# A change to a kernel

A Trainium2 kernel in Tile. Each change is traced through the code before it is run; then its result is given, and at the end why.

## The inputs

From the reference program:

~~~python
D_MODEL = 1024
BATCH = 1
SEQ = 512
DEPTH = 1
MEM_LEN = 256
HEAD_DIM = 64
ATTN_WIDTH = D_MODEL // 2
N_Q_HEADS = ATTN_WIDTH // HEAD_DIM
N_KV_HEADS = N_Q_HEADS // 4
Q_PER_KV = N_Q_HEADS // N_KV_HEADS
WINDOW = 128
BLOCK = 128
CONV_CH = D_MODEL // 4
CONV_WIDTH = 31
MEM_WIDTH = D_MODEL // 4
N_MEM_HEADS = MEM_WIDTH // HEAD_DIM
MIX_WIDTH = ATTN_WIDTH + CONV_CH + MEM_WIDTH
ROPE_THETA = 500000.0
ROPE_DIM = HEAD_DIM // 4
D_FF = 256 * math.ceil(8 * D_MODEL / 3 / 256)
EPS = 1e-6
Q_COLS = N_Q_HEADS * HEAD_DIM
KV_COLS = N_KV_HEADS * HEAD_DIM
GLU_COLS = 2 * CONV_CH
MQ_COLS = N_MEM_HEADS * HEAD_DIM
IN_COLS = Q_COLS + 2 * KV_COLS + GLU_COLS + MQ_COLS
SPLITS = [Q_COLS, Q_COLS + KV_COLS, Q_COLS + 2 * KV_COLS, Q_COLS + 2 * KV_COLS + GLU_COLS]
DEPTH_2 = 2
N_MIXERS = 2
N_HEADS = 16
N_KV_HEADS_2 = 4
GROUP = N_HEADS // N_KV_HEADS_2
IDX_HEADS = 8
IDX_DIM = 64
TOPK_MAX = 256
Q_BLOCK = 128
ROPE_THETA_2 = 10000.0
CONV_WIDTH_2 = 3
NORM_EPS = 1e-6
def setup_inputs(seed=0):
    out = dict(first_inputs(seed))
    for name, value in second_inputs(seed + 1).items():
        if name != "x":
            out[name + "_2"] = value
    return out
def setup_inputs(seed=0):
    import zlib
    import numpy as np
    out = dict(_drawn_inputs(seed))
    spreads = {}
    factors = {'g_q': 7.972,
     'g_k': 7.877,
     'sinks': 64.0,
     'b_dw': 3.859,
     'g_conv_ln': 2.918,
     'b_conv_ln': 8.0,
     'g_mem': 8.0,
     'g_mq': 8.0,
     'g_mk': 8.0,
     'norm1_g_2': 4.602,
     'norm2_g_2': 7.299,
     'attn_q_norm_g_2': 8.0,
     'attn_k_norm_g_2': 8.0,
     'idx_k_ln_g_2': 8.0,
     'idx_k_ln_b_2': 8.0}
    for name, (base, spread) in spreads.items():
        noise = np.random.default_rng([zlib.crc32(name.encode()), seed]).standard_normal(out[name].shape)
        drawn = base * np.exp(spread * noise) if base else spread * noise
        out[name] = __import__('jax').numpy.asarray(drawn.astype(out[name].dtype))
    for name, factor in factors.items():
        out[name] = (out[name] * factor).astype(out[name].dtype)
    return out
~~~

## The kernel

This version passes the check below.

~~~python
from contextlib import ExitStack
import concourse.bass as bass
import concourse.tile as tile
from concourse import mybir
F32 = mybir.dt.float32
F32R = mybir.dt.float32r
I32 = mybir.dt.int32
AF = mybir.ActivationFunctionType
OP = mybir.AluOpType
AX = mybir.AxisListType
P = 128
T = 512
NB = 4
D = 1024
KD = 8
DFF = 2816
KF = 22
MEM = 256
HD = 64
GROUPS = ((0, 8), (8, 8), (16, 6))
EPS = 1e-6
NEG = -1e30
TAKEN = -3e38
TOPK = 128
NBUF = 19
AH = 1
AD = 2
WPRI = 0
NRAW = 6
NW = 5
HT = T // 2
HALVES = (slice(0, HT), slice(HT, T))
INV_FREQ_1 = [1.0, 0.1939227432012558, 0.03760603070259094, 0.007292664609849453, 0.0014142135623842478,
              0.00027424818836152554, 5.3182957344688475e-05, 1.0313385246263351e-05]
INV_FREQ_2 = [1.0, 0.7498942017555237, 0.5623413324356079, 0.4216965138912201, 0.3162277638912201,
              0.23713737726211548, 0.17782793939113617, 0.1333521455526352, 0.10000000149011612,
              0.0749894231557846, 0.05623413249850273, 0.04216964915394783, 0.03162277489900589,
              0.023713737726211548, 0.017782794311642647, 0.013335213996469975, 0.009999999776482582,
              0.007498942315578461, 0.005623413249850273, 0.0042169648222625256, 0.003162277629598975,
              0.0023713738191872835, 0.0017782794311642647, 0.0013335214462131262, 0.0010000000474974513,
              0.0007498941849917173, 0.000562341301701963, 0.0004216965171508491, 0.0003162277571391314,
              0.00023713737027719617, 0.00017782794020604342, 0.0001333521504420787]
NF1, NF2 = 8, 32
NF = NF1 + NF2
MAGIC = 12582912.0
INV_2PI = 0.15915494309189535
PI2_A = 6.28125
PI2_B = 0.0019350051879882812
PI2_C = 3.0199159819e-07
HALF_PI = 1.5707963267948966
PI_IN = 3.1415925
VEC = {}
_n = 0
for _name, _w in (
    ("g_ffn1", 8), ("g_mix", 8), ("g_mem", 8), ("g_ffn2", 8), ("norm1", 16), ("norm2", 16), ("ada_b", 96),
    ("b_dw", 2), ("g_ln", 2), ("b_ln", 2), ("w_dw", 62), ("conv_w", 24), ("gq_rest", 1), ("gk_rest", 1), ("g_mq", 1),
    ("g_mk", 1), ("gq", 16), ("gk", 16), ("gq2", 64), ("gk2", 64), ("gi", 64), ("bi", 64), ("sinks", 8),
):
    VEC[_name] = (_n, _n + _w)
    _n += _w
NVEC = _n
NCONST = 128 + 256 + NF
def body(tc, io, out, upto=None):
    nc = tc.nc
    ctx = ExitStack()
    with ctx:
        def pool(name, **kw):
            return ctx.enter_context(tc.tile_pool(name=name, **kw))
        one = pool("one", bufs=1)
        wp = pool("wp", bufs=1)
        yp = pool("yp", bufs=8)
        bp = pool("bp", bufs=NBUF)
        sp = pool("sp", bufs=1)
        pp = pool("pp", bufs=1, space=bass.MemoryType.PSUM)
        def btile(shape=(P, T), dt=F32, name="b"):
            return bp.tile(list(shape), dt, tag="b", name=name, bufs=NBUF)
        def ytile(shape=(P, NB, T), dt=F32R, name="y"):
            return yp.tile(list(shape), dt, tag="y", name=name, bufs=8)
        def small(w, name, bufs=4, dt=F32):
            return sp.tile([P, w], dt, tag=name, name=name, bufs=bufs)
        def acc(shape=(P, T), name="acc"):
            return pp.tile(list(shape), F32, tag="acc", name=name, bufs=4)
        def aux(shape=(P, T), name="aux"):
            return pp.tile(list(shape), F32, tag="aux", name=name, bufs=4)
        act = nc.scalar.activation
        tt = nc.vector.tensor_tensor
        ts = nc.vector.tensor_scalar
        stt = nc.vector.scalar_tensor_tensor
        mm = nc.tensor.matmul
        const = one.tile([P, NCONST], F32, name="const")
        vec = one.tile([P, NVEC], F32, name="vec")
        posi = one.tile([P, 2 * NB], I32, name="posi")
        nc.sync.dma_start(out=vec, in_=io["vec"])
        x = [one.tile([P, T], F32, name=f"x{k}") for k in range(KD)]
        ident = const[:, 0:128]
        band = const[:, 128:384]
        causal = const[:, 256:384]
        invf = const[:, 384:384 + NF]
        ones = one.tile([P, 1], F32, name="ones")
        nc.vector.memset(ones, 1.0)
        mhalf = one.tile([P, 64], F32, name="mhalf")
        nc.gpsimd.memset(mhalf, -0.5)
        def V(name, i=None, n=1):
            a, b = VEC[name]
            return vec[:, a:b] if i is None else vec[:, a + i:a + i + n]
        def split_hi(hi, src, scale=None, bias=None):
            if bias is not None:
                act(hi, src, AF.Identity, bias=bias)
            elif scale is not None:
                act(hi, src, AF.Copy, scale=scale)
            else:
                act(hi, src, AF.Copy)
        def split_lo(lo, src, hi, scale=None, bias=None):
            h = hi.bitcast(F32)
            if bias is not None:
                stt(out=lo, in0=src, scalar=bias, in1=h, op0=OP.add, op1=OP.subtract)
            elif scale is not None:
                stt(out=lo, in0=src, scalar=scale, in1=h, op0=OP.mult, op1=OP.subtract)
            else:
                tt(lo, src, h, op=OP.subtract)
        def split(hi, lo, src, **kw):
            split_hi(hi, src, **kw)
            split_lo(lo, src, hi, **kw)
        def weights(ap, n=1024, pool_lo=False):
            with tc.high_priority(offset=WPRI):
                return weights_(ap, n, pool_lo)
        def weights_(ap, n, pool_lo):
            raw = wp.tile([P, 1024], F32, tag="raw", name="raw", bufs=NRAW)
            hi = wp.tile([P, 1024], F32R, tag="whi", name="whi", bufs=NW)
            lo = wp.tile([P, 1024], F32R, tag="wlo", name="wlo", bufs=NW)
            nc.sync.dma_start(out=raw[:, 0:n], in_=ap)
            split_hi(hi[:, 0:n], raw[:, 0:n])
            if pool_lo:
                nc.gpsimd.tensor_tensor(lo[:, 0:n], raw[:, 0:n], hi[:, 0:n].bitcast(F32), op=OP.subtract)
            else:
                split_lo(lo[:, 0:n], raw[:, 0:n], hi[:, 0:n])
            return hi, lo
        def mm3(o, ah, al, bh, bl, first, last):
            mm(o, ah, bh, start=first, stop=False)
            mm(o, ah, bl, start=False, stop=False)
            mm(o, al, bh, start=False, stop=last)
        def rsqrt(dst, var, n):
            nc.gpsimd.tensor_tensor(dst, var, mhalf[:, 0:n], op=OP.pow)
        def bc(ap, shape, axis):
            return ap.unsqueeze(axis).to_broadcast(list(shape))
        class Pair:
            def __init__(self, hi, lo):
                self.hi, self.lo = hi, lo
        class Chunks:
            def __init__(self, n=KD, name="h"):
                self.t = [(ytile(name=name + "hi"), ytile(name=name + "lo")) for _ in range(n // NB)]
            def hi(self, k):
                return self.t[k // NB][0][:, k % NB, :]
            def lo(self, k):
                return self.t[k // NB][1][:, k % NB, :]
        def feat_part(o, w, h, n, c, order=None):
            hi, lo = w
            order = order or range(n)
            for i, k in enumerate(order):
                r = slice(k * P, (k + 1) * P)
                mm3(o[:, c], hi[:, r], lo[:, r], h.hi(k)[:, c], h.lo(k)[:, c], i == 0, i == n - 1)
        def feat(ap, h, n=KD, halves=False, w=None, order=None):
            w = w or weights(ap, n * P)
            o = acc()
            for c in HALVES if halves else (slice(0, T),):
                feat_part(o, w, h, n, c, order)
            return o
        def toks(aps, h, cols, nb=NB, halves=False, pool_lo=False):
            o = [acc() for _ in range(nb)]
            aps = [aps[i] for i in range(4)]
            ws = [None] * 4
            for bs in (range(0, 2), range(2, 4)) if halves else (range(nb),):
                for i, ap in enumerate(aps):
                    if ws[i] is None:
                        ws[i] = weights(ap, pool_lo=pool_lo)
                    hi, lo = ws[i]
                    for j in range(2):
                        k = 2 * i + j
                        c = slice(j * cols, (j + 1) * cols)
                        for b in bs:
                            r = slice(b * P, (b + 1) * P)
                            mm(o[b][:, 0:cols], h.hi(k)[:, r], hi[:, c], start=(k == 0), stop=False)
                            mm(o[b][:, 0:cols], h.lo(k)[:, r], hi[:, c], start=False, stop=False)
                            mm(o[b][:, 0:cols], h.hi(k)[:, r], lo[:, c], start=False, stop=(k == KD - 1))
            return o
        class Norm:
            def __init__(self, g, shift=None, src=None, nt=T):
                self.g, self.shift, self.nt = g, shift, nt
                self.src = src or x
                self.ss = self.h = self.R = None
            def alloc(self):
                if self.h is None:
                    self.h = Chunks()
            def squares(self, m, c):
                if self.ss is None:
                    self.ss = btile(name="ss")
                    self.r = small(NB, "rstd")
                if m == 0:
                    act(self.ss[:, c], self.src[m][:, c], AF.Square)
                else:
                    sq = btile(name="sq")
                    act(sq[:, c], self.src[m][:, c], AF.Square)
                    tt(self.ss[:, c], self.ss[:, c], sq[:, c], op=OP.add)
            def chunk(self, m, c):
                if self.shift is None:
                    self.alloc()
                    split(self.h.hi(m)[:, c], self.h.lo(m)[:, c], self.src[m][:, c], scale=self.g[:, m:m + 1])
                else:
                    self.squares(m, c)
            def rstd(self, c):
                b0, b1 = c.start // P, c.stop // P
                s = aux([P, NB], name="ssum")
                for b in range(b0, b1):
                    mm(s[:, b:b + 1], self.ss[:, b * P:(b + 1) * P], ones, start=(b == b0), stop=(b == b1 - 1))
                v = small(NB, "var")
                ts(v[:, b0:b1], s[:, b0:b1], 1.0 / D, EPS, op0=OP.mult, op1=OP.add)
                rsqrt(self.r[:, b0:b1], v[:, b0:b1], b1 - b0)
            def wide(self, c):
                rb = aux(name="rb")
                for b in range(c.start // P, c.stop // P):
                    nc.tensor.transpose(rb[:, b * P:(b + 1) * P], self.r[:, b:b + 1].to_broadcast([P, P]), ident)
                return rb
            def late(self, wide=True):
                c = slice(0, self.nt)
                for m in range(KD):
                    self.squares(m, c)
                self.rstd(c)
                if wide:
                    self.R = btile(name="R")
                    act(self.R, self.wide(c), AF.Copy)
            def finish(self, c):
                if self.shift is None:
                    return
                self.rstd(c)
                rb = self.wide(c)
                self.alloc()
                for m in range(KD):
                    t = btile(name="nt")
                    stt(out=t[:, c], in0=self.src[m][:, c], scalar=self.g[:, m:m + 1], in1=rb[:, c], op0=OP.mult, op1=OP.mult)
                    split(self.h.hi(m)[:, c], self.h.lo(m)[:, c], t[:, c], bias=self.shift[:, m:m + 1])
        crow = one.tile([P, D], F32, name="crow")
        mod = [one.tile([P, 48], F32, name=f"mod{i}") for i in range(2)]
        gm = [[one.tile([P, KD], F32, name=f"gm{i}{j}") for j in range(2)] for i in range(2)]
        def ada_steps():
            for i in range(2):
                for s in range(6):
                    for m in range(KD):
                        raw = wp.tile([P, 1024], F32, tag="raw", name="raw", bufs=NRAW)
                        nc.sync.dma_start(out=raw, in_=io["ada_w"][i, s * KD + m])
                        nc.vector.tensor_tensor_reduce(out=raw, in0=raw, in1=crow, scale=1.0, scalar=0.0, op0=OP.mult,
                                                       op1=OP.add, accum_out=mod[i][:, s * KD + m:s * KD + m + 1])
                        if m == KD - 1:
                            c = slice(s * KD, (s + 1) * KD)
                            tt(mod[i][:, c], mod[i][:, c], V("ada_b", i * 48 + s * KD, KD), op=OP.add)
                            if s in (1, 4):
                                j, nm = (0, "norm1") if s == 1 else (1, "norm2")
                                stt(out=gm[i][j], in0=mod[i][:, c], scalar=1.0, in1=V(nm, i * KD, KD),
                                    op0=OP.add, op1=OP.mult)
                        yield
        ada = ada_steps()
        def ada_go(n):
            for _ in range(n):
                if next(ada, "end") == "end":
                    return
        def mod_part(i, s):
            return mod[i][:, s * KD:(s + 1) * KD]
        def project(wpieces, n, src, coef, nxt, order=None):
            s = [coef if isinstance(coef, float) else coef[:, m:m + 1] for m in range(KD)]
            def update(m, o, c):
                stt(out=x[m][:, c], in0=o[:, c], scalar=s[m], in1=x[m][:, c], op0=OP.mult, op1=OP.add)
                if nxt is not None:
                    nxt.chunk(m, c)
            full = slice(0, T)
            for m in range(KD // 2):
                update(m, feat(wpieces[m], src, n, order=order), full)
            ws = [weights(wpieces[m], n * P) for m in range(KD // 2, KD)]
            for c in HALVES:
                for w, m in zip(ws, range(KD // 2, KD)):
                    o = acc()
                    feat_part(o, w, src, n, c)
                    update(m, o, c)
                if nxt is not None:
                    nxt.finish(c)
        def ffn(norm, wg, wu, wd, coef, nxt, ada_n=0, ada_from=0, w0=None, side={}):
            h = norm.h
            for gi, (k0, n) in enumerate(GROUPS):
                hid = Chunks(name="hid")
                for m in range(k0, k0 + n):
                    gp = feat(wg[m], h, halves=(m == 0), w=w0 if m == 0 else None)
                    up = feat(wu[m], h, halves=True) if m == 0 else None
                    if m == 0 and norm.shift is None:
                        norm.late()
                    R = norm.R
                    s = btile(name="s")
                    if R is not None:
                        tt(s, gp, R, op=OP.mult)
                        act(s, s, AF.Silu)
                    else:
                        act(s, gp, AF.Silu)
                    if m:
                        up = feat(wu[m], h)
                    if R is not None:
                        tt(s, s, R, op=OP.mult)
                    tt(s, s, up, op=OP.mult)
                    split(hid.hi(m - k0), hid.lo(m - k0), s)
                    if m >= ada_from:
                        ada_go(ada_n)
                    if m in side:
                        side[m]()
                pieces = [wd[m, :, k0 * P:(k0 + n) * P] for m in range(KD)]
                if gi < len(GROUPS) - 1:
                    for m in range(KD):
                        o = feat(pieces[m], hid, n)
                        stt(out=x[m], in0=o, scalar=coef if isinstance(coef, float) else coef[:, m:m + 1], in1=x[m],
                            op0=OP.mult, op1=OP.add)
                elif nxt is not None:
                    project(pieces, n, hid, coef, nxt)
                else:
                    for m in range(KD):
                        w = weights(pieces[m], n * P)
                        for c in HALVES if m == KD - 1 else (slice(0, T),):
                            o = acc()
                            feat_part(o, w, hid, n, c)
                            stt(out=x[m][:, c], in0=o[:, c], scalar=coef[:, m:m + 1], in1=x[m][:, c], op0=OP.mult, op1=OP.add)
                            nc.sync.dma_start(out=out[m * P:(m + 1) * P, c], in_=x[m][:, c])
        def out_proj(w, y, coef, nxt, order=None):
            project([w[m] for m in range(KD)], KD, y, coef, nxt, order)
        cosb = one.tile([P, NB, NF], F32, name="cosb")
        sinb = one.tile([P, NB, NF], F32, name="sinb")
        t1q = [one.tile([P, NB, NF1], F32, name=f"t1q{i}") for i in range(4)]
        t1k = [one.tile([P, NB, NF1], F32, name=f"t1k{i}") for i in range(4)]
        tabs = {n: (one.tile([P, NB, HD], F32, name=f"C{n}"), one.tile([P, NB, HD], F32, name=f"S{n}")) for n in "qki"}
        def tables():
            posf = small(2 * NB, "posf", 1)
            nc.vector.tensor_copy(posf, posi)
            sh = [P, NB, NF]
            w = NB * NF
            ang = btile(name="ang")[:, 0:w].rearrange("p (b f) -> p b f", b=NB)
            tt(ang[:, :, 0:NF1], bc(posf[:, 0:NB], [P, NB, NF1], 2), bc(invf[:, 0:NF1], [P, NB, NF1], 1), op=OP.mult)
            tt(ang[:, :, NF1:NF], bc(posf[:, NB:2 * NB], [P, NB, NF2], 2), bc(invf[:, NF1:NF], [P, NB, NF2], 1), op=OP.mult)
            for dst, turn in ((sinb, 0.0), (cosb, 0.25)):
                k = btile(name="turns")[:, 0:w].rearrange("p (b f) -> p b f", b=NB)
                r = btile(name="red")[:, 0:w].rearrange("p (b f) -> p b f", b=NB)
                ts(k, ang, INV_2PI, turn, op0=OP.mult, op1=OP.add)
                ts(k, k, MAGIC, None, op0=OP.add)
                ts(k, k, MAGIC, None, op0=OP.subtract)
                stt(out=r, in0=k, scalar=-PI2_A, in1=ang, op0=OP.mult, op1=OP.add)
                stt(out=r, in0=k, scalar=-PI2_B, in1=r, op0=OP.mult, op1=OP.add)
                stt(out=r, in0=k, scalar=-PI2_C, in1=r, op0=OP.mult, op1=OP.add)
                if turn:
                    ts(r, r, HALF_PI, None, op0=OP.add)
                ts(r, r, PI_IN, -PI_IN, op0=OP.min, op1=OP.max)
                act(dst, r, AF.Sin)
            s1 = [P, NB, NF1]
            for tab, g in ((t1q, "gq"), (t1k, "gk")):
                ga, gb = bc(V(g, 0, 8), s1, 1), bc(V(g, 8, 8), s1, 1)
                tt(tab[0], cosb[:, :, 0:NF1], ga, op=OP.mult)
                tt(tab[1], sinb[:, :, 0:NF1], gb, op=OP.mult)
                tt(tab[2], cosb[:, :, 0:NF1], gb, op=OP.mult)
                tt(tab[3], sinb[:, :, 0:NF1], ga, op=OP.mult)
            s2 = [P, NB, NF2]
            c2, s2v = cosb[:, :, NF1:NF], sinb[:, :, NF1:NF]
            for n, g in (("q", "gq2"), ("k", "gk2")):
                ct, st = tabs[n]
                ga, gb = bc(V(g, 0, 32), s2, 1), bc(V(g, 32, 32), s2, 1)
                tt(ct[:, :, 0:32], c2, ga, op=OP.mult)
                tt(ct[:, :, 32:64], c2, gb, op=OP.mult)
                ts(st[:, :, 32:64], s2v, -1.0, None, op0=OP.mult)
                tt(st[:, :, 0:32], st[:, :, 32:64], gb, op=OP.mult)
                tt(st[:, :, 32:64], s2v, ga, op=OP.mult)
            ct, st = tabs["i"]
            nc.vector.tensor_copy(ct[:, :, 0:32], c2)
            nc.vector.tensor_copy(ct[:, :, 32:64], c2)
            ts(st[:, :, 0:32], s2v, -1.0, None, op0=OP.mult)
            nc.vector.tensor_copy(st[:, :, 32:64], s2v)
        def rope16(q, nh, tab):
            sh = [P, NB, nh, NF1]
            v = q.rearrange("p b (h d) -> p b h d", d=HD)
            a, c = v[:, :, :, 0:8], v[:, :, :, 8:16]
            n = NB * nh * NF1
            t = [btile(name="rp")[:, 0:n].rearrange("p (b h f) -> p b h f", b=NB, h=nh) for i in range(4)]
            w = [bc(tab[i], sh, 2) for i in range(4)]
            nc.gpsimd.tensor_tensor(t[0], a, w[0], op=OP.mult)
            nc.gpsimd.tensor_tensor(t[1], c, w[1], op=OP.mult)
            tt(t[2], c, w[2], op=OP.mult)
            tt(t[3], a, w[3], op=OP.mult)
            tt(a, t[0], t[1], op=OP.subtract)
            tt(c, t[2], t[3], op=OP.add)
        def rope64(dst, q, nh, tab, b, mult=None):
            ct, st = tab
            v = q.rearrange("p (h d) -> p h d", d=HD)
            o = dst.rearrange("p (h d) -> p h d", d=HD)
            t = btile(name="rt")[:, 0:nh * HD].rearrange("p (h d) -> p h d", d=HD)
            sh = [P, nh, 32]
            nc.gpsimd.tensor_tensor(t[:, :, 0:32], v[:, :, 32:64], bc(st[:, b, 0:32], sh, 1), op=OP.mult)
            nc.gpsimd.tensor_tensor(t[:, :, 32:64], v[:, :, 0:32], bc(st[:, b, 32:64], sh, 1), op=OP.mult)
            (mult or nc.vector).tensor_tensor(o, v, bc(ct[:, b, :], [P, nh, HD], 1), op=OP.mult)
            tt(o, o, t, op=OP.add)
        def head_squares(v, src, nh, scale=None):
            sq = btile(name="hsq")[:, 0:nh * HD]
            if scale is None:
                act(sq, src, AF.Square)
            else:
                act(sq, src, AF.Square, scale=scale)
            nc.vector.tensor_reduce(v, sq.rearrange("p (h d) -> p h d", d=HD), axis=AX.X, op=OP.add)
        def head_rstd(r, v):
            ts(v, v, 1.0 / HD, EPS, op0=OP.mult, op1=OP.add)
            act(r, v, AF.Sqrt)
            nc.vector.reciprocal(r, r)
            tt(v, v, r, op=OP.mult)
            tt(v, v, r, op=OP.mult)
            ts(v, v, -0.5, 1.5, op0=OP.mult, op1=OP.add)
            tt(r, r, v, op=OP.mult)
        def scale_heads(dst, src, r, nh):
            tt(dst.rearrange("p (h d) -> p h d", d=HD), src.rearrange("p (h d) -> p h d", d=HD),
               bc(r, [P, nh, HD], 2), op=OP.mult)
        def transposes(src, n, name="tp"):
            o = aux([P, NB, P], name=name)
            for i in range(n):
                nc.tensor.transpose(o[:, i, :], src[i], ident)
            return o
        def twice(dst, src, n, r=None):
            o = dst.rearrange("p (h t d) -> p h t d", t=2, d=HD)
            v = src.rearrange("p (h d) -> p h d", d=HD).unsqueeze(2).to_broadcast([P, n, 2, HD])
            if r is None:
                nc.vector.tensor_copy(o, v)
            else:
                tt(o, v, r.unsqueeze(2).unsqueeze(3).to_broadcast([P, n, 2, HD]), op=OP.mult)
        def split_twice(hi, lo, src, n, **kw):
            sh = [P, n, 2, HD]
            v = src.rearrange("p (h d) -> p h d", d=HD).unsqueeze(2).to_broadcast(sh)
            hv = hi.rearrange("p (h t d) -> p h t d", t=2, d=HD)
            lv = lo.rearrange("p (h t d) -> p h t d", t=2, d=HD)
            split_hi(hv, v, **kw)
            for i in range(n):
                split_lo(lv[:, i], v[:, i], hv[:, i], **kw)
        class Attend:
            def __init__(self, heads, qt, kget, nk, mask, sc, negsink, vget, dst, whole=False, act_heads=2):
                self.whole, self.act_heads = whole, act_heads
                self.a = heads, qt, kget, nk, mask, sc, negsink, vget, dst
            def scores(self):
                heads, qt, kget, nk, mask, sc, negsink, vget, dst = self.a
                per = 4 if nk <= 2 * P else 2
                sb = [wp.tile([P, 1024], F32, tag="raw", name="S", bufs=NRAW) for _ in range(4 // per)]
                self.S = S = [sb[i // per][:, (i % per) * nk:(i % per + 1) * nk] for i in range(4)]
                self.src = list(S)
                hp = 2 if nk <= 2 * P else 1
                sets = [[0, 2], [1, 3]] if hp == 2 else [[i] for i in range(4)]
                mx = small(4, "mx", 6)
                for g0 in range(0, len(sets), 2):
                    two = sets[g0:g0 + 2]
                    os = [acc([P, T], name="S") for _ in two]
                    for e in range(hp):
                        c = slice(e * nk, (e + 1) * nk)
                        for step in range(3):
                            for g, o in zip(two, os):
                                qh, ql = qt(heads[g[e]])
                                kh, kl = kget(heads[g[e]])
                                mm(o[:, c], (qh, qh, ql)[step], (kh, kl, kh)[step], start=(e == 0 and step == 0),
                                   stop=(e == hp - 1 and step == 2), skip_group_check=True)
                        for g, o in zip(two, os):
                            i = g[e]
                            if mask is not None:
                                nc.vector.tensor_tensor_reduce(out=S[i], in0=o[:, c], in1=mask, scale=1.0, scalar=TAKEN,
                                                               op0=OP.add, op1=OP.max, accum_out=mx[:, i:i + 1])
                            else:
                                nc.vector.tensor_reduce(mx[:, i:i + 1], o[:, c], axis=AX.X, op=OP.max)
                                self.src[i] = o[:, c]
                self.negm = negm = small(4, "negm", 6)
                stt(out=negm, in0=mx, scalar=-1.0, in1=sc, op0=OP.mult, op1=OP.mult)
                if negsink is not None:
                    tt(negm, negm, negsink, op=OP.min)
            def weigh(self):
                heads, qt, kget, nk, mask, sc, negsink, vget, dst = self.a
                S, negm = self.S, self.negm
                den = small(4, "den", 6)
                for i in range(4):
                    act(S[i], self.src[i], AF.Exp, scale=sc[:, i:i + 1], bias=negm[:, i:i + 1], accum_out=den[:, i:i + 1])
                if negsink is not None:
                    e = small(4, "es", 6)
                    tt(e, negm, negsink, op=OP.subtract)
                    act(e, e, AF.Exp)
                    tt(den, den, e, op=OP.add)
                rec = small(4, "rec", 6)
                nc.vector.reciprocal(rec, den)
                for i in range(4):
                    if i < self.act_heads:
                        act(S[i], S[i], AF.Copy, scale=rec[:, i:i + 1])
                    else:
                        ts(S[i], S[i], rec[:, i:i + 1], None, op0=OP.mult)
            def apply(self):
                heads, qt, kget, nk, mask, sc, negsink, vget, dst = self.a
                S = self.S
                nkb = nk // P
                y = aux(name="y")
                for j0 in range(0, nkb, 2):
                    if self.whole:
                        w = wp.tile([P, 2, T], F32, tag="wlo", name="pt", bufs=NW)
                    else:
                        hi = wp.tile([P, 2, T], F32R, tag="whi", name="pthi", bufs=NW)
                        lo = wp.tile([P, 2, T], F32R, tag="wlo", name="ptlo", bufs=NW)
                    for j in range(j0, min(j0 + 2, nkb)):
                        pt = transposes([S[i][:, j * P:(j + 1) * P] for i in range(4)], 4, name="pT")
                        if self.whole:
                            if j % 2:
                                nc.vector.tensor_copy(w[:, j - j0, :], pt.rearrange("p h q -> p (h q)"))
                            else:
                                act(w[:, j - j0, :], pt.rearrange("p h q -> p (h q)"), AF.Copy)
                            for n, (c, v) in enumerate(vget(heads, j)):
                                mm(y[:, c], v, w[:, j - j0, c], start=(j == 0 and n == 0), stop=(j == nkb - 1),
                                   skip_group_check=True)
                            continue
                        split(hi[:, j - j0, :], lo[:, j - j0, :], pt.rearrange("p h q -> p (h q)"))
                        for n, (c, vh, vl) in enumerate(vget(heads, j)):
                            ph, pl = hi[:, j - j0, c], lo[:, j - j0, c]
                            mm(y[:, c], vh, ph, start=(j == 0 and n == 0), stop=False, skip_group_check=True)
                            mm(y[:, c], vl, ph, start=False, stop=False, skip_group_check=True)
                            mm(y[:, c], vh, pl, start=False, stop=(j == nkb - 1), skip_group_check=True)
                yv = y.rearrange("p (c t q) -> p c t q", c=2, t=2)
                for t in range(2):
                    f = slice(t * HD, (t + 1) * HD)
                    split(dst.hi[f], dst.lo[f], yv[f, :, t, :])
        def pipeline(units, ahead=2, side=None):
            n = len(units)
            made = {}
            for u in range(n + ahead):
                if u < n:
                    made[u] = units[u]()
                    made[u].scores()
                if 0 <= u - ahead + 1 < n:
                    made[u - ahead + 1].weigh()
                if 0 <= u - ahead < n:
                    made[u - ahead].apply()
                    made[u - ahead] = None
                if side is not None:
                    side(u)
        mkt = Pair(btile((P, 2, MEM), F32R, "mkthi"), btile((P, 2, MEM), F32R, "mktlo"))
        mv = btile((P, 2, MEM), F32, "mv")
        class MemH:
            t = []
            @staticmethod
            def hi(k):
                return MemH.t[k // 2][0][:, k % 2, :]
            @staticmethod
            def lo(k):
                return MemH.t[k // 2][1][:, k % 2, :]
        def memory_kv():
            src = []
            for i in range(4):
                mx_ = btile((P, 2, MEM), F32, "memx")
                nc.sync.dma_start(out=mx_, in_=io["memt"][i * 256:(i + 1) * 256, :].rearrange("(k p) t -> p k t", p=P))
                src += [mx_[:, 0, :], mx_[:, 1, :]]
                MemH.t.append((btile((P, 2, MEM), F32R, "memhi"), btile((P, 2, MEM), F32R, "memlo")))
            nmem = Norm(V("g_mem"), src=src, nt=MEM)
            nmem.h = MemH
            for m in range(KD):
                nmem.chunk(m, slice(0, MEM))
            nmem.late(wide=False)
            o = toks(io["w_mem_kv"], MemH, T, nb=2)
            for b in range(2):
                r = nmem.r[:, b:b + 1]
                mk = btile(name="mk")[:, 0:MEM]
                act(mk, o[b][:, 0:MEM], AF.Copy, scale=r)
                act(mv[:, b, :], o[b][:, MEM:2 * MEM], AF.Copy, scale=r)
                rk = small(16, "rhead")[:, 0:4]
                head_squares(rk, mk, 4)
                ts(rk, rk, 1.0 / HD, EPS, op0=OP.mult, op1=OP.add)
                rsqrt(rk, rk, 4)
                scale_heads(mk, mk, rk, 4)
                tp = transposes([mk[:, j * P:(j + 1) * P] for j in range(2)], 2)
                s = slice(b * P, (b + 1) * P)
                split(mkt.hi[:, :, s], mkt.lo[:, :, s], tp[:, 0:2, :], scale=V("g_mk"))
        norm_ffn1 = Norm(V("g_ffn1"))
        for m in range(KD):
            nc.sync.dma_start(out=x[m], in_=io["xt"][m * P:(m + 1) * P, :])
            norm_ffn1.chunk(m, slice(0, T))
            if m == 1:
                w0 = weights(io["w_ffn1_gate"][0])
        nc.sync.dma_start(out=const, in_=io["const"])
        nc.sync.dma_start(out=posi, in_=io["pos"])
        nc.sync.dma_start(out=crow, in_=io["c"])
        act(crow, crow, AF.Silu)
        norm_mix = Norm(V("g_mix"))
        ffn(norm_ffn1, io["w_ffn1_gate"], io["w_ffn1_up"], io["w_ffn1_down"], 0.5, norm_mix, ada_n=2, ada_from=2, w0=w0, side={3: memory_kv, 10: tables})
        cacc = []
        def conv_in(i, halves):
            gp = feat(io["w_u"][2 * i], norm_mix.h, halves=halves)
            if norm_mix.R is None:
                norm_mix.late()
            R = norm_mix.R
            sg = btile(name="sg")
            tt(sg, gp, R, op=OP.mult)
            act(sg, sg, AF.Sigmoid)
            tt(sg, sg, R, op=OP.mult)
            ap = feat(io["w_u"][2 * i + 1], norm_mix.h)
            pad = sp.tile([P, 30 + T], F32, tag="pad", name="pad", bufs=2)
            nc.gpsimd.memset(pad[:, 0:30], 0.0)
            tt(pad[:, 30:30 + T], sg, ap, op=OP.mult)
            ca = btile(name="cacc")
            ts(ca, pad[:, 0:T], V("w_dw", i * 31), V("b_dw", i), op0=OP.mult, op1=OP.add)
            cacc.append((ca, pad, i))
        def conv_taps(i, a, b):
            ca, pad, _ = cacc[i]
            for t in range(a, b):
                stt(out=ca, in0=pad[:, t:t + T], scalar=V("w_dw", i * 31 + t), in1=ca, op0=OP.mult, op1=OP.add)
        conv_in(0, True)
        conv_in(1, False)
        vat = ytile((P, NB, 256), F32, name="vat")
        qat, qbt = ytile(dt=F32, name="qat"), ytile(dt=F32, name="qbt")
        ktt = ytile(name="ktt")
        kt = Pair(ktt[:, 0:2, :], ktt[:, 2:4, :])
        nsink = small(8, "nsink", 1)
        ts(nsink, V("sinks"), -1.0, None, op0=OP.mult)
        qa = [qat[:, b, :] for b in range(NB)]
        qb = [qbt[:, b, :] for b in range(NB)]
        hq, hk = small(NB * 8, "hq", 1), small(NB * 6, "hk", 1)
        rq, rk = small(NB * 8, "rq", 1), small(NB * 6, "rk", 1)
        o = toks(io["w_kmv"], norm_mix.h, T)
        for b in range(NB):
            act(qb[b][:, 0:384], o[b][:, 0:384], AF.Copy, scale=norm_mix.r[:, b:b + 1])
            act(vat[:, b, :].rearrange("p (h t d) -> p h t d", t=2, d=HD),
                o[b][:, 384:512].rearrange("p (h d) -> p h d", d=HD).unsqueeze(2).to_broadcast([P, 2, 2, HD]),
                AF.Copy, scale=norm_mix.r[:, b:b + 1])
        for b in range(NB):
            head_squares(hk[:, b * 6:b * 6 + 6], qb[b][:, 0:384], 6)
        rope16(qbt[:, :, 0:128], 2, t1k)
        head_rstd(rk, hk)
        for b in range(NB):
            kn = btile(name="kn")
            twice(kn[:, 0:256], qb[b][:, 0:128], 2, rk[:, b * 6:b * 6 + 2])
            tk = transposes([kn[:, 0:128], kn[:, 128:256]], 2)
            s = slice(b * P, (b + 1) * P)
            split(kt.hi[:, :, s], kt.lo[:, :, s], tk[:, 0:2, :], scale=V("gk_rest"))
        ts(rk, rk, HD ** -0.5, None, op0=OP.mult)
        mqt = []
        for b in range(NB):
            tk = transposes([qb[b][:, 128:256], qb[b][:, 256:384]], 2)
            m = Pair(btile((P, 2, P), F32R, "mqthi"), btile((P, 2, P), F32R, "mqtlo"))
            split(m.hi, m.lo, tk[:, 0:2, :], scale=V("g_mq"))
            mqt.append(m)
        o = toks(io["w_q"], norm_mix.h, T)
        for b in range(NB):
            act(qa[b], o[b], AF.Copy, scale=norm_mix.r[:, b:b + 1])
        for b in range(NB):
            head_squares(hq[:, b * 8:b * 8 + 8], qa[b], 8)
        rope16(qat, 8, t1q)
        head_rstd(rq, hq)
        ts(rq, rq, HD ** -0.5, None, op0=OP.mult)
        yc = Chunks(name="ya")
        def half_of(h):
            return slice((h % 2) * HD, (h % 2 + 1) * HD)
        def swa_units(b):
            s = slice(b * P, (b + 1) * P)
            nk = P if b == 0 else 2 * P
            k0 = max(b - 1, 0)
            made = {}
            def queries():
                if not made:
                    tq = transposes([qa[b][:, j * P:(j + 1) * P] for j in range(4)], 4)
                    made["q"] = Pair(btile((P, NB, P), F32R, "qthi"), btile((P, NB, P), F32R, "qtlo"))
                    split(made["q"].hi, made["q"].lo, tq, scale=V("gq_rest"))
            def q_of(h):
                return made["q"].hi[half_of(h), h // 2, :], made["q"].lo[half_of(h), h // 2, :]
            def k_of(h):
                c = slice(k0 * P, k0 * P + nk)
                return kt.hi[half_of(h), h // 4, c], kt.lo[half_of(h), h // 4, c]
            def v_of(hs, j):
                c = slice((hs[0] // 4) * P, (hs[0] // 4 + 1) * P)
                return [(slice(0, T), vat[:, k0 + j, c])]
            def mq_of(h):
                return mqt[b].hi[half_of(h), h // 2, :], mqt[b].lo[half_of(h), h // 2, :]
            def mk_of(h):
                return mkt.hi[half_of(h), h // 2, :], mkt.lo[half_of(h), h // 2, :]
            def mv_of(hs, j):
                return [(slice(i * 256, (i + 1) * 256), mv[:, j, i * P:(i + 1) * P]) for i in range(2)]
            def window(g):
                def unit():
                    queries()
                    d = Pair(yc.t[0][0][:, 2 * g:2 * g + 2, s], yc.t[0][1][:, 2 * g:2 * g + 2, s])
                    return Attend(list(range(4 * g, 4 * g + 4)), q_of, k_of, nk, causal if b == 0 else band,
                                  rq[:, b * 8 + 4 * g:b * 8 + 4 * g + 4], nsink[:, 4 * g:4 * g + 4], v_of, d, whole=True, act_heads=AH)
                return unit
            def memory():
                return Attend([0, 1, 2, 3], mq_of, mk_of, MEM, None, rk[:, b * 6 + 2:b * 6 + 6], None, mv_of,
                              Pair(yc.t[1][0][:, 2:4, s], yc.t[1][1][:, 2:4, s]), whole=True, act_heads=AH)
            return [memory, window(0), window(1)]
        xn = [btile(name="xn") for _ in range(2)]
        def conv_norm(b):
            s = slice(b * P, (b + 1) * P)
            tc_ = transposes([cacc[i][0][:, s] for i in range(2)], 2)
            st = small(6, "bst")
            nc.vector.bn_stats(out=st, in_=tc_[:, 0:2, :].rearrange("p a b -> p (a b)"))
            mvr = small(2, "bagg")
            nc.vector.bn_aggr(out=mvr, in_=st)
            rs = small(1, "brs")
            ts(rs, mvr[:, 1:2], EPS, None, op0=OP.add)
            rsqrt(rs, rs, 1)
            c = btile(name="cn")[:, 0:256]
            ts(c, tc_[:, 0:2, :].rearrange("p a b -> p (a b)"), mvr[:, 0:1], rs, op0=OP.subtract, op1=OP.mult)
            back = transposes([c[:, 0:P], c[:, P:2 * P]], 2)
            for i in range(2):
                act(xn[i][:, s], back[:, i, :], AF.Copy)
        def beside(u):
            if u < 4:
                for i in range(2):
                    conv_taps(i, 1 + 8 * u, min(31, 9 + 8 * u))
            elif 6 <= u < 10:
                conv_norm(u - 6)
        units = [swa_units(b) for b in range(NB)]
        pipeline([u[0] for u in units] + [w for u in units for w in u[1:]], side=beside, ahead=2)
        for i in range(2):
            act(xn[i], xn[i], AF.Silu, scale=V("g_ln", i), bias=V("b_ln", i))
            split(yc.hi(4 + i), yc.lo(4 + i), xn[i])
        norm_ffn2 = Norm(V("g_ffn2"))
        out_proj(io["w_out"], yc, 1.0, norm_ffn2, order=(6, 7, 0, 1, 2, 3, 4, 5))
        n1 = Norm(gm[0][0], shift=mod_part(0, 0))
        ffn(norm_ffn2, io["w_ffn2_gate"], io["w_ffn2_up"], io["w_ffn2_down"], 0.5, n1, ada_n=3)
        h = n1.h
        qit = Pair(ytile(name="qithi"), ytile(name="qitlo"))
        kit = Pair(btile(dt=F32R, name="kithi"), btile(dt=F32R, name="kitlo"))
        wi = one.tile([P, NB, 8], F32, name="wi")
        o = toks(io["w_qi"], h, T, halves=True)
        for b in range(NB):
            s = slice(b * P, (b + 1) * P)
            q = btile(name="qi")
            act(q, o[b], AF.Copy)
            qr = btile(name="qir")
            rope64(qr, q, 8, tabs["i"], b)
            tq = transposes([qr[:, j * P:(j + 1) * P] for j in range(4)], 4)
            split(qit.hi[:, :, s], qit.lo[:, :, s], tq)
        o = feat(io["w_kiwi"], h)
        kw = btile(name="kw")
        act(kw, o, AF.Copy)
        kwt = transposes([kw[:, b * P:(b + 1) * P] for b in range(NB)], NB)
        for b in range(NB):
            s = slice(b * P, (b + 1) * P)
            act(wi[:, b, :], kwt[:, b, 64:72], AF.Copy, scale=8 ** -0.5 * 64 ** -0.5)
            st = small(6, "bst")
            nc.vector.bn_stats(out=st, in_=kwt[:, b, 0:64])
            mvr = small(2, "bagg")
            nc.vector.bn_aggr(out=mvr, in_=st)
            rs = small(1, "brs")
            ts(rs, mvr[:, 1:2], EPS, None, op0=OP.add)
            rsqrt(rs, rs, 1)
            kn = small(64, "kin", 2)
            ts(kn, kwt[:, b, 0:64], mvr[:, 0:1], rs, op0=OP.subtract, op1=OP.mult)
            tt(kn, kn, V("gi"), op=OP.mult)
            tt(kn, kn, V("bi"), op=OP.add)
            kr = small(64, "kir", 2)
            rope64(kr, kn, 1, tabs["i"], b)
            kd = btile(name="kd")[:, 0:128]
            twice(kd, kr, 1)
            tk = transposes([kd], 1)
            split(kit.hi[:, s], kit.lo[:, s], tk[:, 0, :])
        masks = [causal]
        sel = []
        for b in range(1, NB):
            nk = (b + 1) * P
            s = slice(b * P, (b + 1) * P)
            w = btile(name="score")[:, 0:nk]
            for hh in range(8):
                f = slice((hh % 2) * HD, (hh % 2 + 1) * HD)
                so = aux(name="si")[:, 0:nk]
                mm3(so, qit.hi[f, hh // 2, s], qit.lo[f, hh // 2, s], kit.hi[f, 0:nk], kit.lo[f, 0:nk], True, True)
                r = btile(name="relu")[:, 0:nk]
                act(r, so, AF.Relu)
                if hh == 0:
                    ts(w, r, wi[:, b, 0:1], None, op0=OP.mult)
                else:
                    stt(out=w, in0=r, scalar=wi[:, b, hh:hh + 1], in1=w, op0=OP.mult, op1=OP.add)
            tt(w[:, b * P:nk], w[:, b * P:nk], causal, op=OP.add)
            sel.append(w)
            masks.append(w)
        def topk_rounds():
            for w in sel:
                for _ in range(TOPK // 8):
                    m8 = small(8, "m8", 2)
                    nc.vector.max(out=m8, in_=w)
                    nc.vector.match_replace(out=w, in_to_replace=m8, in_values=w, imm_value=TAKEN)
                    yield
                ts(w, w, 0.5 * TAKEN, NEG, op0=OP.is_gt, op1=OP.mult)
        rounds = topk_rounds()
        def rounds_go(n):
            for _ in range(n):
                if next(rounds, "end") == "end":
                    return
        kt2 = Pair(ytile(name="kt2hi"), ytile(name="kt2lo"))
        v2 = [btile(name="v2") for _ in range(NB)]
        ks = []
        kv, kr4 = small(16, "kv", 1), small(16, "kr4", 1)
        o = toks(io["w_kv2"], h, T)
        for b in range(NB):
            s = slice(b * P, (b + 1) * P)
            k = btile(name="k2")[:, 0:256]
            act(k, o[b][:, 0:256], AF.Copy)
            act(v2[b].rearrange("p (h t d) -> p h t d", t=2, d=HD),
                o[b][:, 256:512].rearrange("p (h d) -> p h d", d=HD).unsqueeze(2).to_broadcast([P, 4, 2, HD]), AF.Copy)
            ks.append(k)
            head_squares(kv[:, b * 4:(b + 1) * 4], k, 4)
            rounds_go(2)
        head_rstd(kr4, kv)
        for b in range(NB):
            s = slice(b * P, (b + 1) * P)
            kr = btile(name="k2r")[:, 0:256]
            rope64(kr, ks[b], 4, tabs["k"], b)
            kd = btile(name="kd")
            twice(kd, kr, 4, kr4[:, b * 4:(b + 1) * 4])
            tk = transposes([kd[:, g * P:(g + 1) * P] for g in range(4)], 4)
            split(kt2.hi[:, :, s], kt2.lo[:, :, s], tk)
            rounds_go(1)
        q2 = [ytile(dt=F32, name="q2") for _ in range(2)]
        qv, sq2 = small(NB * 16, "qv", 1), small(NB * 16, "sq2", 1)
        for i in range(2):
            o = toks(io["w_q2"][4 * i:4 * i + 4], h, T)
            c = slice(i * 32, (i + 1) * 32)
            for b in range(NB):
                act(q2[i][:, b, :], o[b], AF.Copy)
            for b in range(NB):
                head_squares(qv[:, i * 32 + b * 8:i * 32 + (b + 1) * 8], q2[i][:, b, :], 8)
                rope64(q2[i][:, b, :], q2[i][:, b, :], 8, tabs["q"], b, mult=nc.gpsimd)
                rounds_go(2)
            head_rstd(sq2[:, c], qv[:, c])
            ts(sq2[:, c], sq2[:, c], HD ** -0.5, None, op0=OP.mult)
        yd = Chunks(name="yd")
        def dsa_units(b, i):
            s = slice(b * P, (b + 1) * P)
            nk = (b + 1) * P
            made = {}
            def queries():
                if not made:
                    tq = transposes([q2[i][:, b, j * P:(j + 1) * P] for j in range(4)], 4)
                    made["q"] = Pair(btile((P, NB, P), F32R, "qt2hi"), btile((P, NB, P), F32R, "qt2lo"))
                    split(made["q"].hi, made["q"].lo, tq)
            def q_of(h_):
                return made["q"].hi[half_of(h_), (h_ // 2) % 4, :], made["q"].lo[half_of(h_), (h_ // 2) % 4, :]
            def k_of(h_):
                return kt2.hi[half_of(h_), h_ // 4, 0:nk], kt2.lo[half_of(h_), h_ // 4, 0:nk]
            def v_of(hs, j):
                c = slice((hs[0] // 4) * P, (hs[0] // 4 + 1) * P)
                return [(slice(0, T), v2[j][:, c])]
            def four(g):
                def unit():
                    queries()
                    hs = list(range(8 * i + 4 * g, 8 * i + 4 * g + 4))
                    d = Pair(yd.t[i][0][:, 2 * g:2 * g + 2, s], yd.t[i][1][:, 2 * g:2 * g + 2, s])
                    return Attend(hs, q_of, k_of, nk, masks[b][:, 0:nk], sq2[:, i * 32 + b * 8 + 4 * g:i * 32 + b * 8 + 4 * g + 4], None, v_of, d, whole=True, act_heads=AD)
                return unit
            return [four(0), four(1)]
        pipeline([u for b in range(NB) for i in range(2) for u in dsa_units(b, i)],
                 side=lambda u: rounds_go(3), ahead=3)
        ada_go(1000)
        n2 = Norm(gm[0][1], shift=mod_part(0, 3))
        out_proj(io["w_out2"], yd, mod_part(0, 2), n2)
        n3 = Norm(gm[1][0], shift=mod_part(1, 0))
        ffn(n2, io["w_ffn_gate0"], io["w_ffn_up0"], io["w_ffn_down0"], mod_part(0, 5), n3)
        ye = Chunks(name="ye")
        for m in range(KD):
            cp = feat(io["w_bcu"][KD + m], n3.h, halves=(m == 0))
            cs = btile(name="cs")
            act(cs, cp, AF.Copy)
            up = feat(io["w_bcu"][2 * KD + m], n3.h, halves=(m == 0))
            pad = sp.tile([P, 30 + T], F32, tag="pad", name="pad", bufs=2)
            nc.gpsimd.memset(pad[:, 28:30], 0.0)
            tt(pad[:, 30:30 + T], cs, up, op=OP.mult)
            z = btile(name="z")
            act(z, pad[:, 28:28 + T], AF.Copy, scale=V("conv_w", m * 3))
            for t in (1, 2):
                stt(out=z, in0=pad[:, 28 + t:28 + t + T], scalar=V("conv_w", m * 3 + t), in1=z, op0=OP.mult, op1=OP.add)
            bp_ = feat(io["w_bcu"][m], n3.h)
            tt(z, z, bp_, op=OP.mult)
            split(ye.hi(m), ye.lo(m), z)
        n4 = Norm(gm[1][1], shift=mod_part(1, 3))
        out_proj(io["w_out3"], ye, mod_part(1, 2), n4)
        ffn(n4, io["w_ffn_gate1"], io["w_ffn_up1"], io["w_ffn_down1"], mod_part(1, 5), None)
def layout(inputs):
    import numpy as np
    a = {k: np.asarray(v) for k, v in inputs.items()}
    c = np.ascontiguousarray
    def feat(w):
        k, m = w.shape
        return c(w.reshape(k // P, P, m // P, P).transpose(2, 1, 0, 3).reshape(m // P, P, k))
    def toks(w):
        n = w.shape[1]
        return c(w.reshape(4, 2, P, n).transpose(0, 2, 1, 3).reshape(4, P, 2 * n))
    def down(w):
        return feat(w)
    def cols(v):
        return v.reshape(-1, P).T
    def rows(v):
        return np.broadcast_to(v.reshape(1, -1), (P, v.size))
    d = {}
    d["xt"] = c(a["x"][0].T)
    d["memt"] = c(a["mem"][0].T)
    for n in ("ffn1", "ffn2"):
        d[f"w_{n}_gate"] = feat(a[f"w_{n}_gate"][0])
        d[f"w_{n}_up"] = feat(a[f"w_{n}_up"][0])
        d[f"w_{n}_down"] = down(a[f"w_{n}_down"][0])
    w = a["w_in"][0]
    d["w_q"] = toks(w[:, 0:512])
    d["w_kmv"] = toks(np.concatenate([w[:, 512:640], w[:, 1280:1536], w[:, 640:768]], axis=1))
    u = feat(w[:, 768:1280])
    d["w_u"] = c(u[[2, 0, 3, 1]])
    d["w_mem_kv"] = toks(a["w_mem_kv"][0])
    d["w_out"] = feat(a["w_out"][0])
    w = a["attn_w_in_2"][0]
    d["w_q2"] = c(np.concatenate([toks(w[:, 0:512]), toks(w[:, 512:1024])]))
    d["w_kv2"] = toks(w[:, 1024:1536])
    d["w_qi"] = toks(w[:, 1536:2048])
    d["w_kiwi"] = feat(np.concatenate([w[:, 2048:2120], np.zeros((D, P - 72), w.dtype)], axis=1))[0]
    d["w_out2"] = feat(a["attn_w_out_2"][0])
    d["w_bcu"] = feat(a["conv_w_in_2"][0])
    d["w_out3"] = feat(a["conv_w_out_2"][0])
    for i in range(2):
        d[f"w_ffn_gate{i}"] = feat(a["ffn_w_gate_2"][i])
        d[f"w_ffn_up{i}"] = feat(a["ffn_w_up_2"][i])
        d[f"w_ffn_down{i}"] = down(a["ffn_w_down_2"][i])
    d["ada_w"] = c(a["ada_w_2"].reshape(2, D, 48, P).transpose(0, 2, 3, 1))
    d["c"] = c(rows(a["c_2"][0]))
    gq, gk = a["g_q"][0], a["g_k"][0]
    one16 = np.ones(16, gq.dtype)
    v = {
        "g_ffn1": cols(a["g_ffn1"][0]), "g_mix": cols(a["g_mix"][0]), "g_mem": cols(a["g_mem"][0]),
        "g_ffn2": cols(a["g_ffn2"][0]), "norm1": cols(a["norm1_g_2"]), "norm2": cols(a["norm2_g_2"]),
        "ada_b": cols(a["ada_b_2"]), "b_dw": cols(a["b_dw"][0]),
        "g_ln": cols(a["g_conv_ln"][0]), "b_ln": cols(a["b_conv_ln"][0]),
        "w_dw": a["w_dw"][0].reshape(31, 2, P).transpose(2, 1, 0).reshape(P, 62),
        "conv_w": a["conv_w_2"][0].reshape(3, KD, P).transpose(2, 1, 0).reshape(P, 24),
        "gq_rest": np.concatenate([one16, gq[16:], one16, gq[16:]])[:, None],
        "gk_rest": np.concatenate([one16, gk[16:], one16, gk[16:]])[:, None],
        "g_mq": np.concatenate([a["g_mq"][0]] * 2)[:, None], "g_mk": np.concatenate([a["g_mk"][0]] * 2)[:, None],
        "gq": rows(gq[0:16]), "gk": rows(gk[0:16]), "gq2": rows(a["attn_q_norm_g_2"][0]),
        "gk2": rows(a["attn_k_norm_g_2"][0]), "gi": rows(a["idx_k_ln_g_2"][0]), "bi": rows(a["idx_k_ln_b_2"][0]),
        "sinks": rows(a["sinks"][0]),
    }
    d["vec"] = c(np.concatenate([v[n] for n in VEC], axis=1))
    d["pos"] = c(np.concatenate([a["positions"].reshape(NB, P).T, a["positions_2"].reshape(NB, P).T], axis=1))
    q = np.arange(P)[:, None]
    k = np.arange(2 * P)[None, :]
    rel = q + P - k
    const = np.zeros((P, NCONST), np.float32)
    const[:, 0:128] = np.eye(P, dtype=np.float32)
    const[:, 128:384] = np.where((rel >= 0) & (rel < P), 0.0, NEG)
    const[:, 384:] = np.array(INV_FREQ_1 + INV_FREQ_2, np.float32)
    d["const"] = const
    return d
def kernel(**inputs):
    import numpy as np
    import concourse.bacc as bacc
    from concourse.bass_utils import run_bass_kernel_spmd
    arrays = layout(inputs)
    nc = bacc.Bacc("TRN2", target_bir_lowering=False, num_devices=1)
    io = {n: nc.dram_tensor(n, a.shape, mybir.dt.from_np(a.dtype), kind="ExternalInput").ap() for n, a in arrays.items()}
    out = nc.dram_tensor("out_0_dram", (D, T), F32, kind="ExternalOutput").ap()
    with tile.TileContext(nc) as tc:
        body(tc, io, out)
    r = run_bass_kernel_spmd(nc, [arrays], core_ids=[0])
    return np.ascontiguousarray(r.results[0]["out_0_dram"].T)[None]
~~~

## The check

Each version is built for the chip and then run in the instruction-level simulator with its race detector on. The run must end, and the outputs must be finite and agree with the reference within bounds. A version can fail by a data race, a semaphore race, a deadlock, NaN or inf, wrong values, a read of memory that it has not written, or a refusal by the build. The simulator fills memory that was never written with NaN and refuses most reads of bytes that still belong to an earlier tile. Tile gives a tile its slot at its first write; tiles of one tag take their slots in the order in which the code first writes them, while other ready work may be reordered; a deadlock over slots is found when the kernel is built.

## Change 1, to the kernel above

~~~diff
--- before.py
+++ after.py
@@ -527,8 +527,8 @@
                 if u < n:
                     made[u] = units[u]()
                     made[u].scores()
-                if 0 <= u - ahead + 1 < n:
-                    made[u - ahead + 1].weigh()
+                if 0 <= u - 1 < n:
+                    made[u - 1].weigh()
                 if 0 <= u - ahead < n:
                     made[u - ahead].apply()
                     made[u - ahead] = None
@@ -707,7 +707,7 @@
             elif 6 <= u < 10:
                 conv_norm(u - 6)
         units = [swa_units(b) for b in range(NB)]
-        pipeline([u[0] for u in units] + [w for u in units for w in u[1:]], side=beside, ahead=2)
+        pipeline([u[0] for u in units] + [w for u in units for w in u[1:]], side=beside, ahead=3)
         for i in range(2):
             act(xn[i], xn[i], AF.Silu, scale=V("g_ln", i), bias=V("b_ln", i))
             split(yc.hi(4 + i), yc.lo(4 + i), xn[i])
@@ -847,7 +847,7 @@
                 return unit
             return [four(0), four(1)]
         pipeline([u for b in range(NB) for i in range(2) for u in dsa_units(b, i)],
-                 side=lambda u: rounds_go(3), ahead=3)
+                 side=lambda u: rounds_go(3), ahead=2)
         ada_go(1000)
         n2 = Norm(gm[0][1], shift=mod_part(0, 3))
         out_proj(io["w_out2"], yd, mod_part(0, 2), n2)
~~~

### Trace

1. The diff, in order.
 - `pipeline`: `weigh` index goes from `u - ahead + 1` to `u - 1`. Touches `self.src` (acc PSUM for the memory units), S (tag raw), negm, den, rec, es.
 - First attention call: `ahead` 2 to 3. Apply moves one trip later, with its tags aux, wlo and its writes to `yc`.
 - Second attention call: `ahead` 3 to 2. Apply moves one trip earlier; `side` now runs on one trip fewer.

2. Loop bounds. First call: n = 12, trips 0..14. At u=0 the weigh index is -1 and is skipped; u=1 weighs 0; u=3 scores 3, weighs 2, applies 0; u=12 weighs 11, applies 9; u=14 applies 11, and weigh index 13 fails `0 <= u - 1 < n`. Second call: n = 16, trips 0..17; u=16 weighs 15 and applies 14, u=17 applies 15. Each unit is scored, weighed at the next trip, and applied one or two trips after that. `made[u - ahead] = None` follows the apply. No unit is skipped or touched after None.

3. Do memory units exhaust acc? With `mask is None`, `self.src[i] = o[:, c]` keeps two acc tiles until `act(S[i], self.src[i], AF.Exp...)`. The tag has 4 buffers. u=0 takes 2. u=1 takes 2 more (4 held), then weigh(0) releases 2. u=2 scores with those 2, and weigh(1) releases 2. u=4 is window(0) of block 0: its scores take 2 beside unit 3's 2, then weigh(3) releases. The peak is 4. With the old index, ahead 3 would put weigh(0) after scores(2), needing 6 of 4 in code order; `made[u - 1].weigh()` keeps the distance at one, so this closes.

4. Raw slots, first call, NRAW = 6. nk is 128 or 256, so `per` is 4 and a unit has one tile. A window tile is first written in scores, a memory tile in weigh. At the peak units u, u-1, u-2, u-3 hold 4 tiles. At u=4 unit 4's tile is written before unit 3's: units 1, 2, 4, 3 hold slots, still 4. Closed.

5. Raw slots, second call. For b = 2, 3 nk is 384 or 512, `per` is 2 and a unit takes two tiles. At scores(u), units u, u-1, u-2 hold 2+2+2 = 6 of 6; apply(u-2) reads S in its transposes and frees two before scores(u+1). Six fits exactly and no wait looks forward in the code. acc here: all units have a mask, so S is copied out in scores and each acc tile is released there, even for the two groups of two.

6. Small tags. negm lives from scores to weigh: two units, 6 buffers. mx dies in scores; den, es, rec live only inside weigh. Closed.

7. Tag b, first call, 19 slots. At u=0: mkt 2, mv 1, mqt 8, cacc 2, total 13. At u=4 `queries()` adds 2 and every mqt tile has had its last scores read by trip 3. mv is held until apply(3), now u=6 instead of 5; there xn 2, cacc 2, query pair up to 4, cn 1 and mv 1 total 10. Does the later apply hold query tiles? No: `q_of` is called only in scores. Closed.

8. yp, 8 slots. vat, qat, qbt, ktt are 4; norm_mix.h's 4 are last read by `toks(io["w_q"]...)`, so yc's 4 are available at apply(0). vat is read up to u=14; `norm_ffn2` allocates in `out_proj`, after the pipeline's last apply. In the second call yd 4, q2 2, kt2 2 make 8, with h and qit finished earlier.

9. aux: apply holds y and rotates pT, one in use plus a successor, of 4. `conv_norm` opens its tiles after apply has split y. Neither holds a tile across trips.

10. Side work. `beside` needs u up to 9; 15 trips cover it. `rounds_go`: before the pipeline 8 + 4 + 16 = 28 calls. The first mask completes at call 17, before unit 4. The second needs call 33, third call 49; after trip 7 there are 52, after trip 11 there are 64. So `masks[b]` is final, in code order, before scores at u=8 and u=12, which do not move. The lost trip removes only calls past the end of the generator.

11. PSUM accesses. VectorE's reduce and ScalarE's Exp both read a memory unit's acc bank, and the Trainium skill's PSUM page makes two engines on one bank and quadrant a collision. The Exp takes bias from negm, which is computed from mx, the reduces' output, so all four reduces precede every Exp of that unit. Matmul reuse of the bank follows its slot release.

12. Numbers. Each unit's arithmetic and its destination slices are unchanged; yc's chunks are all written before `out_proj` reads them. The riskiest access is the memory unit's S read from acc across a trip, closed by `made[u - 1].weigh()` at 4 of 4 banks, with 6 of 6 raw slots in the second call next. No fault was found; the forecast is a pass.

Verdict before the run: it passes the check (chance of passing: 95 in 100).

### Result

The version passed the check.

## Why change 1 passed

A near version deadlocked:

~~~text
DeadlockException: Deadlock detected!
Tile pad_12957 (needed by I-12958, InstMemset from kernel.py::863) is waiting for a slot of tag 'pad' (without tag= or offset=, a tile's tag is its name) of pool 'sp' (bufs=2); all of that tag's slots are held by pad_12747, pad_12852.
Tile S_3733 (needed by I-3735, InstMatmult from kernel.py::459) is waiting for a slot of tag 'acc' of pool 'pp' (bufs=4); all of that tag's slots are held by S_3608, S_3609, S_3657, S_3658.
If the tiles on a line above must be live at the same time, raise bufs= for their tag or give some of them another tag.
  line 954, in kernel: with tile.TileContext(nc) as tc:
~~~

From that version to this one:

~~~diff
--- before.py
+++ after.py
@@ -528,6 +528,6 @@
                     made[u] = units[u]()
                     made[u].scores()
-                if 0 <= u - ahead + 1 < n:
-                    made[u - ahead + 1].weigh()
+                if 0 <= u - 1 < n:
+                    made[u - 1].weigh()
                 if 0 <= u - ahead < n:
                     made[u - ahead].apply()
@@ -848,5 +848,5 @@
             return [four(0), four(1)]
         pipeline([u for b in range(NB) for i in range(2) for u in dsa_units(b, i)],
-                 side=lambda u: rounds_go(3))
+                 side=lambda u: rounds_go(3), ahead=2)
         ada_go(1000)
         n2 = Norm(gm[0][1], shift=mod_part(0, 3))
~~~

The risky place is the four memory units at the head of the first pipeline call. With `mask is None`, `self.src[i] = o[:, c]` leaves scores in two acc tiles per unit until `act(S[i], self.src[i], AF.Exp` in `weigh` reads them, and acc has `bufs=4`. `made[u - 1].weigh()` reads unit 0 after scores(1), before scores(2) needs slots, so code order peaks at 4.

The near version kept `u - ahead + 1`. Its first call is not in the diff between the two versions, so it also had `ahead=3`. There, in code order, weigh(0) came at u=2, after scores(2): three units want 6 slots. The message shows acc running short: an `InstMatmult`, by its place likely unit 4's, waits for acc with S_3608, S_3609, S_3657 and S_3658 holding all four, likely the pairs of units 2 and 3. Why the scheduler did not move weigh(2) ahead of the blocked matmul is not printed. The pad wait is likely a consequence further down the code. The other differing line writes out `ahead=2`, already the default, so it is inert.

The rule, from the message and the check's text: a tile waits for a slot of its tag at first write, and a wait that never ends is found at build. In the second call every unit has a mask and copies its scores out of acc; for b = 2 and 3 its raw tiles count 6 of `NRAW = 6`.

The trace in hindsight. The forecast was right. Step 3 decided it: it counted acc at 4 of 4 and said that the old index at ahead 3 would need "6 of 4 in code order". Recounted: 15 and 18 trips, 28 rounds before the second pipeline, 52 after trip 7, 64 after trip 11, 13 b tiles at u=0, 6 raw tiles for b = 2 and 3. The result settles the tight raw count in step 5 and the longer hold on mv in step 7 for this build and simulator. Step 11's bank ordering is clean in the simulator; on a chip it is not run.

To carry over. When a software pipeline's depth changes, count the PSUM tiles that each unit holds between the stage that fills them and the stage that reads them, at the first trips, against `bufs`. Units without a mask here hold two acc tiles until `weigh`; with acc at `bufs=4`, `weigh` one trip after scores keeps them at 4 of 4 in code order.
